# Hybrid delta-rule attention and windowed pooling layer with gated feed-forward

A Trainium2 kernel in Tile, and a series of changes to it. Each change is traced through the code, then its result is given.

The kernel runs 2,048 prompt tokens in four blocks of 512, with 64 sample tokens added to the first block. Projections use weights and activations split into a high and a low part. For each head, `Front` chains build decay and triangular factors in PSUM banks tagged `b0` to `b2`, `Head` chains carry the state `Sp` over the chunks, and `pool_group` chains compute windowed means. `out_proj` adds the residual and stores `x2d`, which the second phase reads back for the norm, the gated feed-forward and the final norm. Apart from the activation-table preload, instructions are first noted by `Machine`, which picks an issue order from modelled times, while the framework below it allocates slots by tag and adds the semaphores.

## The inputs

The reference program's inputs, by name, type and shape:

~~~text
x_prompt: float32 [1, 2048, 1024]
x_sample: float32 [1, 64, 1024]
state_conv: float32 [1, 1, 3, 1536]
state_delta: float32 [1, 1, 4, 128, 128]
state_pool: float32 [1, 1, 15, 512]
norm1_w: float32 [1, 1024]
w_in: float32 [1, 1024, 2568]
conv_w: float32 [1, 4, 1536]
a_log: float32 [1, 4]
dt_bias: float32 [1, 4]
onorm_w: float32 [1, 128]
pool_w: float32 [1, 4, 128, 128]
pool_scale: float32 [1, 512]
w_out: float32 [1, 1024, 1024]
norm2_w: float32 [1, 1024]
w_gate: float32 [1, 1024, 2816]
w_up: float32 [1, 1024, 2816]
w_down: float32 [1, 2816, 1024]
normf_w: float32 [1024]
~~~

## The kernel

This version passes the check below. Parts that the changes do not touch are left out, as marked.

~~~python
import collections
import heapq
from contextlib import ExitStack
import concourse.bass as bass
import concourse.tile as tile
from concourse import mybir
from concourse._compat import with_exitstack
F16 = mybir.dt.float16
BF16 = mybir.dt.bfloat16
F32 = mybir.dt.float32
F32R = mybir.dt.float32r
AF = mybir.ActivationFunctionType
ALU = mybir.AluOpType
PSUM = bass.MemoryType.PSUM
DRAM = bass.MemoryType.DRAM
P = 128
D = 1024
KT = D // P
SEQ = 2048
DEC = 64
NTOK = SEQ + DEC
C = 128
NF = 22
EPS = 1e-6
NH = 4
WIN = (2, 4, 8, 16)
HP = 15
PB = (512, 512, 512, 512)
NB = tuple(n + (DEC if j == 0 else 0) for j, n in enumerate(PB))
T0 = tuple(sum(NB[:j]) for j in range(len(NB)))
NBLK = len(PB)
MB = max(NB)
SO = PB[0] + 3
PSO = PB[0] + HP
# ... lines 35 to 37 left out
YX = PB[0] + 3 + DEC
PX = PB[0] + 2 * HP + DEC
SUBS2 = ((0, N2), (N2, N2))
FGROUPS = (4, 4, 2, 4, 4, 4)
SDOWN = (1, 2)
FW = ("11", "S1", "S2", "12", "S3", "S4", "22")
FH = ("11", "T1", "T2", "21", "T3", "22", "T4")
OUT_AFTER = 1
class Op:
    __slots__ = ("eng", "call", "rank", "occ", "lat", "ldw", "preds", "reads", "succs", "left", "ready", "start", "order", "size", "tiles", "store", "port", "kind")
class Machine:
    SYNC = {"tensor": 0.055, "vector": 0.033, "scalar": 0.033, "gpsimd": 0.08, "sync": 0.028}
    OWN = {"vector": 0.035, "scalar": 0.033, "gpsimd": 0.1}
    def __init__(self, nc):
        self.nc, self.ops, self.seen, self.boost, self.n = nc, [], {}, 0, 0
        self.tiles, self.slots, self.queue, self.parked, self.later, self.early = {}, {}, {}, {}, {}, 0
        self.free = {e: 0.0 for e in ("tensor", "vector", "scalar", "gpsimd", "sync")}
        self.last, self.at = None, 0.0
        self.busy = {"vector": 0.0, "gpsimd": 0.0}
        self.wire = 0.0
        self.gone = 0.0
        for e in self.free:
            setattr(self, e, Engine(self, e))
    @staticmethod
    def span(ap):
# ... lines 63 to 66 left out
        if ap.space == DRAM:
            W = t.shape[-1]
# ... lines 69 to 72 left out
        W = pat[0][0]
# ... lines 74 to 110 left out
    def tile(self, name, tag, bufs, early, behind):
        self.tiles[name] = [tag, False, 0, 0.0, early]
        if behind:
            self.slots.setdefault(tag, [])
            self.later[tag] = bufs
        else:
            self.slots.setdefault(tag, [0.0] * bufs)
        self.queue.setdefault(tag, collections.deque()).append(name)
# ... lines 119 to 159 left out
    def issue(self):
# ... lines 161 to 166 left out
        def free(op):
            for nm in op.tiles:
                if not self.tiles[nm][1]:
                    self.parked.setdefault(nm, []).append(op)
                    return serve(self.tiles[nm][0])
            heapq.heappush(wait[op.eng], (op.ready, op.order, op))
        def serve(tag):
            q = self.queue[tag]
            nm = next((nm for nm in (q if tag[1] == "mm" else list(q)[:1]) if nm in self.parked), None)
            if nm and self.slots[tag]:
                q.remove(nm)
                at, self.tiles[nm][1] = heapq.heappop(self.slots[tag]), True
                for op in self.parked.pop(nm):
                    op.ready = max(op.ready, at)
                    free(op)
                serve(tag)
# ... lines 183 to 197 left out
        while len(out) < len(ops):
            best = None
            for e in self.free:
                if ready[e]:
                    t = self.free[e]
                    if e == "sync":
                        t = max(t, self.wire - (BACKLOG if ready[e][0][0] < front + AHEAD_OPS else IDLE))
                        if wait[e]:
                            t = min(t, max(self.free[e], wait[e][0][0]))
                elif wait[e]:
                    t = max(self.free[e], wait[e][0][0])
                else:
                    continue
# ... lines 211 to 259 left out
    def run(self, op, t):
        op.start = t
        if op.eng == "tensor":
            free, kind = self.free["tensor"], op.kind
            if self.last == kind and op.ready <= free:
                op.start = max(t, self.at + op.ldw)
            elif kind == "r":
                if op.ready <= free:
                    op.start = max(op.ready, free - (0.028 if self.last == "h" else 0.081))
                op.occ, op.lat = op.occ + 0.087, op.lat + 0.087
            elif self.last == "h":
                op.occ, op.lat = op.occ + 0.054, op.lat + 0.054
            else:
                op.occ, op.lat = op.occ + 0.02, op.lat + 0.02
            self.at, self.last = op.start, kind
            self.free["tensor"] = op.start + op.occ
        elif op.eng == "sync":
            self.free["sync"] = t + op.occ
            self.wire = max(self.wire, t + op.occ) + op.size / (400e3 if op.size > 300000 else 320e3)
            op.lat = self.wire + 1.35 - t
        else:
            if op.port:
                other = "gpsimd" if op.eng == "vector" else "vector"
                more = min(max(self.busy[other] - t, 0.0), op.occ)
                op.occ, op.lat = op.occ + more, op.lat + more
                self.busy[op.eng] = t + op.occ
            self.free[op.eng] = t + op.occ
    def done(self, p, q):
        if p.eng == q.eng and p.eng != "sync":
            return p.start + (0.0 if p.eng == "tensor" else p.lat + self.OWN[p.eng] if id(p) in q.reads else p.occ)
        if p.eng == "tensor":
            return p.start + p.lat + MARGIN[q.eng]
        return p.start + p.lat + self.SYNC[q.eng] + MARGIN["sync" if p.eng == "sync" else q.eng]
class Engine:
    def __init__(self, machine, eng):
        self.machine, self.eng = machine, eng
    def __getattr__(self, name):
        return lambda *args, **kw: self.machine.note(self.eng, name, args, kw)
class Pool:
    def __init__(self, machine, pool, early=False, behind=False):
        self.machine, self.pool, self.early, self.behind = machine, pool, early, behind
    def tile(self, shape, dtype, tag, name=None, bufs=1):
        t = self.pool.tile(shape, dtype, tag=tag, name=name, bufs=bufs)
        self.machine.tile(t.tensor.name, (id(self.pool), tag), bufs, self.early, self.behind)
        return t
@with_exitstack
def hybrid_kernel(ctx, tc, a, o):
# ... lines 307 to 313 left out
    def cost(n, dt):
        clock["pe"] += n * (1.67e-3 if dt == F32 else 0.427e-3) + 0.005
    def mm(out, lhsT, rhs, start, stop, **kw):
        nc.tensor.matmul(out, lhsT, rhs, start=start, stop=stop, **kw)
        n = 1
        for d in out.shape[1:]:
            n *= d
        cost(n, rhs.dtype)
    def transpose(out, in_, identity):
        nc.tensor.transpose(out, in_, identity)
        cost(out.shape[-1], F16)
    class Chain:
        def __init__(self, gen, after=0.0, hot=False):
            self.gen, self.at, self.gate, self.done, self.hot = gen, clock["pe"] + after, None, False, hot
            chains.append(self)
# ... lines 329 to 341 left out
        def wait(self):
            drain(lambda: self.done)
        def finish(self):
            while not self.done:
                self.step()
        def runnable(self):
            if self.gate is not None and self.gate():
                self.gate = None
            return self.gate is None
    def pump():
        for c in list(chains):
            if c.runnable() and c.at <= clock["pe"]:
                c.step()
    def drain(until=lambda: False):
        while chains and not until():
            c = min((c for c in chains if c.runnable()), key=lambda c: c.at)
            if c.at > clock["pe"]:
                clock["lost"] = clock.get("lost", 0) + c.at - clock["pe"]
                clock["pe"] = c.at
            c.step()
    ctx.enter_context(tc.manual_schedule())
    tc.nc.scalar.preload_act_table_set("natural_log_exp_and_others")
    def pool(name, where=ctx, early=False, behind=False, **kw):
        return Pool(machine, where.enter_context(tc.tile_pool(name=name, bufs=1, **kw)), early, behind)
    cpool, wpool, opool = pool("cpool"), pool("wpool"), pool("opool")
    dpool = ctx.enter_context(tc.tile_pool(name="dpool", bufs=1, space=DRAM))
# ... lines 368 to 372 left out
    x2d = dpool.tile([KT, P, NTOK], F32, tag="x2d", name="x2d")
    wpd = dpool.tile([KT, P, 512], F32, tag="wpd", name="wpd")
    od = dpool.tile([KT, P, PB[-2]], F32, tag="od", name="od")
    wsd = {"win": dpool.tile([21, 2, P, 1024], F32, tag="wnd", name="wnd"),
           "wout": dpool.tile([KT, 2, P, 1024], F32, tag="wod", name="wod")}
    gsd = {nm: dpool.tile([NF, P, 1024], F32, tag=f"g{nm}", name=f"g{nm}") for nm in KEEP}
    hpd = dpool.tile([NB2, 7, 4, P, N2], F32, tag="hpd", name="hpd")
    def psmm(name):
        if banks:
            banks.append(banks.pop(0))
        tag, n = banks[-1] if banks else ("mm", PSM)
        return psp.tile([P, 512], F32, tag=tag, name=name, bufs=n)
    psg = psmm
    def bank(i, name):
        return psp.tile([P, 512], F32, tag=f"b{i}", name=name, bufs=1)
    x0 = [opool.tile([P, 4, NB[0]], F32, tag="op", name=f"x0_{i}", bufs=2) for i in range(2)]
    S0 = (0, NB[0] // 2), (NB[0] // 2, NB[0] // 2)
    CW = a["consts"].shape[1]
    consts = cp1.tile([P, CW], F32, tag="consts", name="consts")
    ones = cpool.tile([P, P], F32, tag="ones", name="ones")
    nc.vector.memset(ones, 1.0)
    idle = psmm("idle")
    for i in range(WARM):
        mm(idle[:, :P], ones, ones, start=True, stop=True)
    onesr = cpool.tile([P, P], F32R, tag="onesr", name="onesr")
    nc.vector.tensor_copy(onesr, ones)
    epsc = cpool.tile([P, 1], F32, tag="epsc", name="epsc")
    nc.vector.memset(epsc, EPS)
    onec = cpool.tile([P, 1], F32, tag="onec", name="onec")
    nc.vector.memset(onec, 1.0)
    qeps = cpool.tile([P, 1], F32, tag="qeps", name="qeps")
    nc.vector.memset(qeps, P * EPS * EPS)
    nw = cpool.tile([P, 3 * KT], F32, tag="nw", name="nw")
    nc.sync.dma_start(out=nw, in_=a["nw"])
    for lo, n in S0:
        for i in range(0, KT, 2):
            nc.sync.dma_start(out=x0[i // 4][:, i % 4 : i % 4 + 2, lo : lo + n],
                              in_=a["xT"][i : i + 2, :, lo : lo + n].rearrange("k p t -> p k t"))
    n1w, n2w, nfw = (nw[:, i * KT : (i + 1) * KT] for i in range(3))
    plan = []
    for j in range(NBLK):
        win = [("win", m) for m in range(21)]
        at = 5 + 4 * OUT_AFTER
        if j < NBLK - 1:
            plan += win[:at] + ([("wout", m) for m in range(KT)] if j else []) + win[at:]
        else:
# ... lines 419 to 424 left out
    def halves(b, gi):
        return ((0,), (1,)) if (b, gi) == (NB2 - 1, len(groups) - 1) else ((0, 1),)
    def plain(b, gi):
        return b not in SDOWN or len(halves(b, gi)) > 1
# ... lines 429 to 443 left out
    def wtiles(nm, second=False):
        pool, x = (wq["pool"], "2") if second else (wpool, "")
        at = state["at"]
        return (lambda: pool.tile([P, 512], F32, tag="wraw" + x, name=f"wr{nm}_{at}", bufs=3 if second else 4),
                lambda: pool.tile([P, 2, 512], F32R, tag="wsp" + x, name=f"ws{nm}_{at}", bufs=4))
    def wsplit(t, raw, n=512, eng=None):
        nc.scalar.copy(t[:, 0, :n], raw[:, :n])
        (eng or nc.vector).tensor_tensor(out=t[:, 1, :n], in0=raw[:, :n], in1=t[:, 0, :n].bitcast(F32), op=ALU.subtract)
# ... lines 452 to 496 left out
        def get(nm, src):
            raw[nm] = wtiles(nm)[0]()
            nc.sync.dma_start(out=raw[nm], in_=q[src])
# ... lines 500 to 541 left out
    def weights_ahead():
        while state["at"] < len(plan) and len(ready) < AHEAD + 1:
            if plan[state["at"]][0] in ("gu", "dn") and not wq:
                return
            prep()
    def weights(*key):
        weights_ahead()
        k, hl = ready.pop(0)
        assert k == key, (k, key)
        return hl
    def dense(ps, w, acts, lo, n, at=lambda k: (k // 4, k % 4), first=True, last=True):
        for i, (k, t) in enumerate(acts):
            wp, c = at(k)
            ks = slice(c * P, (c + 1) * P)
            for q, (wi, ai) in enumerate(((0, 0), (0, 1), (1, 0))):
                mm(ps[:, :n], w[wp][:, wi, ks], t[:, ai, lo : lo + n],
                   start=(first and i == 0 and q == 0), stop=(last and i == len(acts) - 1 and q == 2))
            pump()
    def product(nm, w, acts):
        ps = psg(nm)[:, :N2]
        for i, t in enumerate(acts):
            ks = slice(i * P, (i + 1) * P)
            for q, (wi, ai) in enumerate(((0, 0), (0, 1), (1, 0))):
                mm(ps, w[:, wi, ks], t[:, ai, :], start=(i == 0 and q == 0), stop=(i == len(acts) - 1 and q == 2))
            pump()
        return ps
    def split(dst, sl, src):
        nc.scalar.copy(dst[:, 0, sl], src)
        tt(dst[:, 1, sl], src, dst[:, 0, sl].bitcast(F32), ALU.subtract)
# ... lines 571 to 578 left out
            def segs(sample):
                if not self.dec:
                    return [(0, 0, self.PB, 0)]
                cut = S0[1][0]
                return [(0, 0, cut, 0), (1, 0, self.PB - cut, cut), (1, self.PB - cut, DEC, sample)]
# ... lines 584 to 586 left out
    def stream_x(src, nm, t0, tag="xs"):
        def get(k, lo, n):
            t = wpool.tile([P, 512], F32, tag=tag, name=f"{nm}{k}_{t0 + lo}", bufs=XBUFS[tag])
            nc.sync.dma_start(out=t[:, :n], in_=src[k, :, t0 + lo : t0 + lo + n])
            return t[:, :n]
        return get
    def rstd_pe(tag, r, src, subs, pool, ttag, tbufs):
        for lo, n in subs:
            rs = r[:, lo : lo + n]
            ps = psg(f"rp{tag}{lo}")
            for k in range(KT):
                sq = pool.tile([P, n], F32, tag=ttag, name=f"sq{k}{tag}{lo}", bufs=tbufs)
                act(sq[:, :n], src(k, lo, n), AF.Square)
                mm(ps[:, :n], ones, sq[:, :n], start=k == 0, stop=k == KT - 1)
            act(rs, ps[:, :n], AF.Ln, bias=epsc, scale=1.0 / D)
            act(rs, rs, AF.Exp, scale=-0.5)
            yield (lo, n)
    def colsum(ps, x, hi, lo):
        nc.scalar.copy(hi, x)
        tt(lo, x, hi.bitcast(F32), ALU.subtract)
        mm(ps, onesr, hi, start=True, stop=False)
        mm(ps, onesr, lo, start=False, stop=True)
    def rstd(tag, r, src, subs, pool, ttag, tbufs, eng):
        for lo, n in subs:
            rs = r[:, lo : lo + n]
            for k in range(KT):
                x = src(k, lo, n)
                if k == 0:
                    act(rs, x, AF.Square)
                else:
                    sq = pool.tile([P, n], F32, tag=ttag, name=f"sq{k}{tag}{lo}", bufs=tbufs)
                    act(sq[:, :n], x, AF.Square)
                    eng.tensor_tensor(out=rs, in0=rs, in1=sq[:, :n], op=ALU.add)
                yield LAT_STAT
            yield WAIT_STAT
            ps = psg(f"rp{tag}{lo}")
            colsum(ps[:, :n], rs, *(pool.tile([P, n], F32R, tag=ttag, name=f"{i}{tag}{lo}", bufs=tbufs) for i in ("hi", "lo")))
            act(rs, ps[:, :n], AF.Ln, bias=epsc, scale=1.0 / D)
            act(rs, rs, AF.Exp, scale=-0.5)
    def split4(four, sl, src):
        nc.scalar.copy(four[:, :, 0, sl], src)
        tt(four[:, :, 1, sl], src, four[:, :, 0, sl].bitcast(F32), ALU.subtract)
    from_x0 = lambda k, lo, n: x0[k // 4][:, k % 4, lo : lo + n]
    def norm_stats(B):
        if B.j == 1:
            B.r = wpool.tile([P, 512], F32, tag="xc", name="rn1", bufs=XBUFS["xc"])
        else:
            B.r = cpool.tile([P, TB2], F32, tag="r", name=f"rn{B.j}")
        if B.j == 0:
            for _ in rstd_pe("n1_0", B.r, from_x0, S0, gp, "ext", 4):
                pass
        else:
            Chain(rstd(f"n1_{B.j}", B.r, stream_x(a["xT"], "xa", B.t0), [(0, B.NB)], gp, "ext", 4, nc.gpsimd))
    def norm_apply(B):
        hh = [bp.tile([P, 4, 2, MB], F32R, tag=f"h{i}", name=f"h{i}_{B.j}") for i in range(2)]
# ... lines 642 to 661 left out
    def evict(B, dst, pp, p, b, n):
        if B.j == 0:
            lo = B.subs[p][0] + b
            tt(dst, pp[p][:, b : b + n], B.r[:, lo : lo + n], ALU.mult)
        else:
            nc.scalar.copy(dst, pp[p][:, b : b + n])
    def project(B, *ms):
        ws = [weights("win", m) for m in ms]
        out = [[bank("ok"[i], f"pp{m}_{i}") if m == B.j == 0 else psmm(f"pp{B.j}_{m}_{lo}")
# ... lines 671 to 678 left out
    def one_k(B, m, w, ps, k, sl):
        t, c = B.h[k][1], slice(k % 4 * P, k % 4 * P + P)
        if m:
            for q, (wi, ai) in enumerate(((0, 0), (0, 1), (1, 0))):
                mm(ps, w[:, wi, c], t[:, ai, sl], start=k == 0 and q == 0, stop=k == KT - 1 and q == 2)
        else:
            cross = (ps, w[:, 1, c], t[:, 1, sl], False, False)
            both = (ps, w[:, 0, c], t[:, 0, sl], k == 0, k == KT - 1)
            for x in (both, cross) if k == 0 else (cross, both):
                mm(*x)
    B = Block(0)
# ... lines 690 to 707 left out
    coef = cp1.tile([64, 1], F32, tag="coef", name="coef")
    act(coef, alog, AF.Exp)
    ts(coef, coef, -1.0, None, ALU.mult)
    selp = cp1.tile([P, 4, 1], F32R, tag="selp", name="selp")
    nc.vector.tensor_copy(selp, names["sel"].unsqueeze(2))
    seln = cp1.tile([P, 4, 1], F32R, tag="seln", name="seln")
    ts(seln, names["sel"].unsqueeze(2), -1.0, None, ALU.mult)
    lm_f = gp.tile([P, 2, 512], F32, tag="Yqk", name="lm_f", bufs=NY).rearrange("p i (l n) -> p (i l) n", n=P)
    nc.sync.dma_start(out=lm_f, in_=a["lmask"])
    lmask = cp1.tile([P, 7, P], F16, tag="lmask", name="lmask")
    nc.vector.tensor_copy(lmask, lm_f[:, :7])
    negm = cp1.tile([P, P], BF16, tag="negm", name="negm")
    nc.vector.tensor_copy(negm, lm_f[:, 7])
    negm2 = cp1.tile([P, P], BF16, tag="negm2", name="negm2")
    nc.vector.tensor_copy(negm2, lm_f[:, 7])
    nc.vector.memset(negm2[:DEC, DEC:], -1e30)
    id16 = cp1.tile([P, P], F16, tag="id16", name="id16")
    nc.vector.tensor_copy(id16, ident)
    idbf = cp1.tile([P, P], BF16, tag="idbf", name="idbf")
    nc.vector.tensor_copy(idbf, ident)
    chist = cp1.tile([P, 12, 3], F32, tag="chist", name="chist")
    nc.vector.memset(chist, 0.0)
    phist = cp1.tile([P, 4, HP], F32, tag="phist", name="phist")
    nc.vector.memset(phist, 0.0)
    Sp = cp1.tile([P, NH, P], F32, tag="Sp", name="Sp")
    nc.vector.memset(Sp, 0.0)
    def bc(t, nch, n):
        return t.unsqueeze(1).to_broadcast([t.shape[0], nch, n])
    fronts = []
    seqs = []
    class Front:
        def __init__(self, tag, B, h, Yqk, Yvz, c0):
            self.tag, self.B, self.h, self.Yqk, self.Yvz, self.c0 = tag, B, h, Yqk, Yvz, c0
            self.off = c0 * C
            self.i = len(fronts)
            self.levels = self.used = self.done = False
            fronts.append(self)
        def ps(self, name):
            return bank(self.i % NLEV, name)
        def before(self, n, what):
            return lambda: self.i < n or getattr(fronts[self.i - n], what)
        def chunk(self, i, c):
            Y, r = (self.Yqk, i) if i < 2 else (self.Yvz, 0)
            return Y[:, r, self.off + c * C : self.off + (c + 1) * C]
        def e(self, t):
            if self.h is None:
                return self.B.ECs[:, t]
            return self.B.EC[:, self.c0 : self.c0 + 2, 4 * t + self.h]
        def rowmm(self, ps, start):
            G = self.B.Ghl
            if self.h is None:
                for h in range(NH):
                    mm(ps[:, h * DEC : (h + 1) * DEC], selp[:, h, :].to_broadcast([P, P]), G[:, SO : SO + DEC],
                       start=start, stop=start or h == NH - 1)
            else:
                mm(ps[:, : 2 * C], selp[:, self.h, :].to_broadcast([P, P]), G[:, self.off : self.off + 2 * C],
                   start=start, stop=True)
        def negmm(self, ps):
            G = self.B.Ghl
            if self.h is None:
                for h in range(NH):
                    mm(ps[:, h * DEC : (h + 1) * DEC], G[:, SO : SO + P], seln[:, h, :].to_broadcast([P, DEC]),
                       start=False, stop=False)
            else:
                for c in range(2):
                    at = self.off + c * C
                    mm(ps[:, c * C : (c + 1) * C], G[:, at : at + C], seln[:, self.h, :].to_broadcast([P, C]),
                       start=False, stop=c == 1, skip_group_check=True)
        def all(self):
            tag, chunk = self.tag, self.chunk
            two = lambda ps: ps[:, : 2 * C].rearrange("p (c n) -> p c n", n=C)
            gt = lambda shape, dt, t, bufs, n="": gp.tile(shape, dt, tag=t, name=f"{t.split('_')[0]}{n}_{tag}", bufs=bufs)
            slot = self.i % NLEV
            lev = lambda dt, t, n="", shape=[P, 2, C], bufs=1: gt(shape, dt, f"{t}_{slot}", bufs, n)
            yield self.before(NOUT, "used")
            kn = self.kn = gt([P, 3, 2], F32, "kn", NOUT + 1)
            ktl = self.ktl = gt([P, 2, P], F32, "ktl", NOUT)
            ptr = self.ps(f"ptk_{tag}")
            for c in range(2):
# ... lines 787 to 791 left out
            act(kn[:, 2], kn[:, 2], AF.Ln, bias=epsc)
            act(kn[:, 0], kn[:, 2], AF.Exp, scale=0.5)
            act(kn[:, 1], kn[:, 2], AF.Exp, scale=-1.0)
            tt(kn[:, 1], kn[:, 1], self.e(1), ALU.mult)
            ts(kn[:, 2], kn[:, 1], -1.0, None, ALU.mult)
            yield self.before(NLEV, "levels")
            TV32 = lev(F32, "TV32", "", [P, 2, 2, C])
            gb = self.ps(f"gb_{tag}")
            self.rowmm(gb, True)
            EG = TV32[:, 0]
            act(EG, two(gb), AF.Exp)
            EL = self.EL = gt([P, NH if self.h is None else 2, 1], F32, "EL", NOUT)
            n = DEC if self.h is None else C
            nc.gpsimd.tensor_copy(EL, EG.rearrange("p c n -> p (c n)").rearrange("p (e n) -> p e n", n=n)[:, :, n - 1 : n])
            Qd = self.Qd = gt([P, 2, C], F32, "Qd", NOUT)
            tt(Qd, self.Yqk[:, 0, self.off : self.off + 2 * C].rearrange("p (c n) -> p c n", n=C), EG, ALU.mult)
            dd = gb if self.h is not None else self.ps(f"dd_{tag}")
            mm(dd[:, : 2 * C], idbf, bc(negm2 if self.h is None else negm, 2, C), start=dd is not gb, stop=False,
               skip_group_check=dd is gb)
            self.negmm(dd)
            if dd is not gb:
                self.rowmm(dd, False)
            Gam = self.QKG = gt([P, 2, C], F32, "Gam", NOUT)
            act(Gam, two(dd), AF.Exp)
            U = lev(F32, "Gst")
            nc.gpsimd.tensor_tensor(out=U, in0=Gam, in1=bc(ident, 2, C), op=ALU.subtract)
            yield LAT_G
            ps = self.ps(f"gr_{tag}")
# ... lines 820 to 823 left out
            for c in range(2):
                stt(U[:, c], v[:, c, 1, :], kn[:, 1, c : c + 1], U[:, c], ALU.mult, ALU.mult)
            tt(Gam, v[:, :, 0, :], Gam, ALU.mult)
            yield LAT_G
            TV = None
            nlev = n.bit_length() - 1
            for l in range(nlev):
# ... lines 831 to 850 left out
                TV = new
                yield LAT_TV
            T, V = TV32[:, 0], TV32[:, 1]
            F = lev(F32, "F")
# ... lines 855 to 866 left out
            X = self.X = gt([P, 2, C], F32, "X", NX)
# ... lines 868 to 880 left out
    class Head:
        def __init__(self, tag, B, h, Yqk, Yvz):
            self.tag, self.B, self.h, self.Yqk, self.Yvz = tag, B, h, Yqk, Yvz
            self.prior, self.done = seqs[-1] if seqs else None, False
            seqs.append(self)
            self.f = [Front(f"{tag}{i}", B, h, Yqk, Yvz, 2 * i) for i in range(1 if h is None else 2)]
            for i, f in enumerate(self.f):
                Chain(f.all(), LAT_SILU + 0.5 * i, True)
            Chain(self.all(), LAT_SILU, True)
        def norm(self, W, po, qsq):
            osq = gp.tile([P, 512], F32, tag="osq", name=f"osq_{self.tag}", bufs=2)
            act(osq[:, :W], po[:, :W], AF.Square)
            tt(osq[:, :W], osq[:, :W], qsq[:, :W], ALU.add)
            yield LAT_A
            ps = bank("k", f"os_{self.tag}")
            if seqs[-1] is self and self.B.j == NBLK - 1:
                mm(ps[:, :W], ones, osq[:, :W], start=True, stop=True)
            else:
                colsum(ps[:, :W], osq[:, :W], *(gp.tile([P, 512], F32R, tag="osh", name=f"os{i}_{self.tag}", bufs=2)[:, :W] for i in "hl"))
            act(osq[:, :W], ps[:, :W], AF.Ln, bias=qeps, scale=1.0 / P)
            act(osq[:, :W], osq[:, :W], AF.Exp, scale=-0.5)
            stt(osq[:, :W], po[:, :W], onw, osq[:, :W], ALU.mult, ALU.mult)
            nc.gpsimd.tensor_tensor(out=osq[:, :W], in0=osq[:, :W], in1=self.Yvz[:, 1, :W], op=ALU.mult)
            return osq
        def squares(self, W):
            qsq = gp.tile([P, 512], F32, tag="osq", name=f"qsq_{self.tag}", bufs=2)
            act(qsq[:, :W], self.Yqk[:, 0, :W], AF.Square, scale=P * EPS**0.5)
            return qsq
        def all(self):
            yield lambda: (self.prior is None or self.prior.done) and self.f[0].done
            yield from self.sample() if self.h is None else self.prompt()
            self.done = True
        def prompt(self):
            tag, h, B = self.tag, self.h, self.B
            S = Sp[:, h, :]
            po = bank("o", f"po_{tag}")
            qsq = self.squares(512)
            for f in self.f:
                yield lambda: f.done
                for c in range(2):
                    pk = bank("k", f"pk{c}_{f.tag}")
                    mm(pk[:, :P], f.chunk(1, c), S, start=True, stop=True)
                    rhs = gp.tile([P, P], F32, tag="rhs", name=f"rhs{c}_{f.tag}", bufs=2)
# ... lines 924 to 926 left out
                    vn = gp.tile([P, P], F32, tag="vn", name=f"vn{c}_{f.tag}", bufs=2)
# ... lines 928 to 942 left out
        def sample(self):
# ... lines 944 to 947 left out
            vnm = gp.tile([P, PX], F32, tag="ext", name=f"vnm_{tag}", bufs=4)[:, :512].rearrange(
# ... lines 949 to 952 left out
            rhs = [gp.tile([P, P], F32, tag="rhs", name=f"rhs{c}_{tag}", bufs=2) for c in range(2)]
# ... lines 954 to 975 left out
    def rows(B, pab):
        j, YW, nch = B.j, B.YW, B.nch
        Ghl = B.Ghl = gp.tile([P, SO + P], F32R, tag="Ghl", name=f"Ghl{j}", bufs=2)
        EC = B.EC = gp.tile([P, 4, 12], F32, tag="EC", name=f"EC{j}", bufs=2)
        xr = gp.tile([64, YX], F32, tag="w2", name=f"xr{j}", bufs=2)
        er = gp.tile([64, YX], F32, tag="w2", name=f"er{j}", bufs=2)
# ... lines 982 to 994 left out
        Rt = gp.tile([P, SO + P], F32, tag="w2", name=f"Rt{j}", bufs=2)
# ... lines 996 to 1012 left out
        if B.dec:
            ECs = B.ECs = cp1.tile([P, 3, 2], F32, tag="ECs", name="ECs")
# ... lines 1015 to 1020 left out
    stash = [wpool.tile([P, 512], F32, tag="xc", name=f"st{i}", bufs=XBUFS["xc"]).rearrange("p (i n) -> p i n", i=2) for i in range(2)]
    def silu(Yt, nm):
        E = gp.tile([P, SO + P], F32, tag="w2", name=f"E{nm}", bufs=2)[:, : Yt.shape[1]]
        act(E, Yt, AF.Exp, scale=-1.0)
        act(E, E, AF.Ln, bias=onec)
        act(E, E, AF.Exp, scale=-1.0)
        tt(Yt, Yt, E, ALU.mult)
    def head_project(B, h, first=None):
# ... lines 1029 to 1031 left out
        Yqk = gp.tile([P, 2, 512], F32, tag="Yqk", name=f"Yqk{j}_{h}", bufs=NY)
        Yvz = gp.tile([P, 2, 512], F32, tag="Yvz", name=f"Yvz{j}_{h}", bufs=NY)
        Yi = [Yqk[:, 0], Yqk[:, 1], Yvz[:, 0], Yvz[:, 1]]
        hs = slice(h * DEC, (h + 1) * DEC)
        Si = [stash[i // 2][:, i % 2, hs] for i in range(4)]
        for i in range(3):
            m = 4 * i + h
            ext = gp.tile([P, PX], F32, tag="ext", name=f"ext{j}_{m}", bufs=4)
            nc.gpsimd.tensor_copy(ext[:, 0:3], chist[:, m, :])
            if B.dec:
                nc.gpsimd.tensor_copy(ext[:, SO : SO + 3], schist[:, m, :])
            pp = first if first and i == 0 else project(B, 1 + 4 * h + i)
            for p, b, n, dst in B.segs:
                evict(B, ext[:, 3 + dst : 3 + dst + n], pp, p, b, n)
            nc.gpsimd.tensor_copy(chist[:, m, :], ext[:, B.PB : B.PB + 3])
            if B.dec:
                nc.gpsimd.tensor_copy(schist[:, m, :], ext[:, SO + DEC : SO + DEC + 3])
            for y, lo, n in [(Yi[i], 0, B.PB)] + ([(Si[i], SO, DEC)] if B.dec else []):
                act(y, ext[:, lo : lo + n], AF.Copy, scale=convw[:, m, 0:1])
                for t in range(1, 4):
                    stt(y, ext[:, lo + t : lo + t + n], convw[:, m, t : t + 1], y, ALU.mult, ALU.add)
        pp = project(B, 4 + 4 * h)
        for p, b, n, dst in B.segs:
# ... lines 1055 to 1057 left out
        out = [Head(f"p{j}_{h}_", B, h, Yqk, Yvz)]
        if B.dec and h == NH - 1:
            for i, Yt in enumerate(stash):
                silu(Yt.rearrange("p i n -> p (i n)"), f"s{i}")
            out.append(Head("s", B, None, *stash))
        return out
    def pool_group(B, g, pp):
        j, PW, win = B.j, B.PW, WIN[g]
        pe = gp.tile([P, PX], F32, tag="ext", name=f"pe{j}_{g}", bufs=4)
        nc.gpsimd.tensor_copy(pe[:, 0:HP], phist[:, g, :])
        if B.dec:
            nc.gpsimd.tensor_copy(pe[:, PSO : PSO + HP], sphist[:, g, :])
        for p, b, n, dst in B.psegs:
            evict(B, pe[:, HP + dst : HP + dst + n], pp, p, b, n)
        nc.gpsimd.tensor_copy(phist[:, g, :], pe[:, B.PB : B.PB + HP])
        if B.dec:
            nc.gpsimd.tensor_copy(sphist[:, g, :], pe[:, PSO + DEC : PSO + DEC + HP])
        cur, step = pe, 1
        while step < win:
            nx = gp.tile([P, PX], F32, tag="pw", name=f"pw{j}_{g}_{step}", bufs=2)
            lo = 2 * step - 1
            nc.gpsimd.tensor_tensor(out=nx[:, lo:PW], in0=cur[:, lo:PW], in1=cur[:, lo - step : PW - step],
                                    op=ALU.add)
            cur, step = nx, 2 * step
        dd = gp.tile([P, PX], F32, tag="pw", name=f"pd{j}_{g}", bufs=2)
        stt(dd[:, HP:PW], cur[:, HP:PW], 1.0 / win, pe[:, HP:PW], ALU.mult, ALU.subtract)
        if j == 0:
            tt(dd[:, HP : HP + 16], cur[:, HP : HP + 16], pcnt[:, g, :], ALU.mult)
            tt(dd[:, HP : HP + 16], dd[:, HP : HP + 16], pe[:, HP : HP + 16], ALU.subtract)
        yield 8.0
        if B.kept:
            nc.sync.dma_start(out=od[4 + g], in_=dd[:, HP:PW])
            return
        yield lambda: B.o is not None
        for s0, sn, dst in [(0, B.PB, 0)] + ([(B.PB, DEC, PSO)] if B.dec else []):
            split(B.o[4 + g], slice(s0, s0 + sn), dd[:, HP + dst : HP + dst + sn])
    def fold_pool():
        for g in range(4):
            ts(poolw[:, g, :], poolw[:, g, :], psc[:, g : g + 1], None, ALU.mult)
            for i in range(2):
                t = wpool.tile([P, 512], F32, tag="xs", name=f"fw{g}_{i}", bufs=XBUFS["xs"])
# ... lines 1099 to 1103 left out
                mm(ps, poolw[:, g, :], t, start=True, stop=True)
                nc.scalar.copy(t, ps)
                nc.sync.dma_start(out=wpd[sl, :, g * P : (g + 1) * P].rearrange("m p c -> p m c"), in_=t3)
                yield LAT_APPLY
    def new_o(B, pool=None, tag="op", bufs=2):
        four = [(pool or opool).tile([P, 4, 2, MB], F32R, tag=tag or f"h{k}", name=f"op{k}_{B.j}", bufs=bufs) for k in range(2)]
        B.o, B.o4 = [four[k // 4][:, k % 4] for k in range(KT)], four[0]
    def pools(B):
        for gs in ((0,), (1,), (2,), (3,)) if B.dec else ((0,), (1,), (2, 3)):
            pps = project(B, *(17 + g for g in gs))
            for g, pp in zip(gs, pps if len(gs) > 1 else (pps,)):
                B.pools.append(Chain(pool_group(B, g, pp)))
    def out_proj(B):
        acts = [(k, B.o[k]) for k in (4, 5, 6, 7, 0, 1, 2, 3)]
        first = 4 if B.kept else KT - 1
        late = [B.j - NBLK + 2] if B.j >= NBLK - 2 else []
        src = stream_x(a["xT"], "xc", B.t0, "xc")
        for ms in ((0, 1), *((m,) for m in range(2, KT))) if B.kept or B.j == NBLK - 1 else ((m,) for m in range(KT)):
            ws = [weights("wout", m, *late) for m in ms]
            for lo, n in B.subs:
                xs = [src(m, lo, n) for m in ms]
                pss = [psmm(f"pz{B.j}_{m}_{lo}") for m in ms]
                for part in (acts[:first], acts[first:]) if len(ms) > 1 else (acts,):
                    for w, ps in zip(ws, pss):
                        dense(ps, w, part, lo, n, first=part[0] is acts[0], last=part[-1] is acts[-1])
                for m, x, ps in zip(ms, xs, pss):
                    tt(x, ps[:, :n], x, ALU.add)
                    nc.sync.dma_start(out=x2d[m, :, B.t0 + lo : B.t0 + lo + n], in_=x)
    def stats2(b, pool, tag, tbufs):
        r = cpool.tile([P, TB2], F32, tag="r", name=f"r{b}")
        src = stream_x(x2d, f"xd{b}_", TB2 * b)
        yield from rstd(f"n2_{b}", r, src, SUBS2, pool, tag, tbufs, nc.gpsimd)
        yield 4.0
        gt = nc.gpsimd.tensor_tensor
        def put(nm, k, t):
            nc.sync.dma_start(out=hpd[b, FH.index(nm), k], in_=t)
        def get(k, i):
            t = src(k, N2 * i, N2)
            stt(t, t, n2w[:, k : k + 1], r[:, N2 * i : N2 * i + N2], ALU.mult, ALU.mult)
            return t
        def new(nm, k):
            return wpool.tile([P, 512], F32, tag="xs", name=f"x{nm}{k}_{b}", bufs=XBUFS["xs"])[:, :N2]
# ... lines 1146 to 1208 left out
    def load_h(b, names):
        for nm in names:
            for k in range(4):
                t = hq[nm][k]
                if "pool" in wq:
                    raw = wq["pool"].tile([P, N2], F32, tag="t", name=f"xh{nm}{k}_{b}", bufs=TB)
                else:
                    raw = wpool.tile([P, 512], F32, tag="xs", name=f"xh{nm}{k}_{b}", bufs=XBUFS["xs"])[:, :N2]
# ... lines 1217 to 1225 left out
    for k in (4, 5, 6, 7, 0, 1, 2, 3):
        t = wpool.tile([P, 512], F32, tag="xc", name=f"od{k}", bufs=XBUFS["xc"])
# ... lines 1228 to 1232 left out
    hA = [bp.tile([P, 6, 2, N2], F32R, tag=f"h{i}", name=f"hA{i}") for i in range(2)]
# ... lines 1234 to 1236 left out
    drain(lambda: all(g.done for g in B.heads) and all(c.done for c in B.pools))
    out_proj(B)
    drain()
    for nm, t in (("cprompt", chist), ("pprompt", phist), ("csamp", schist), ("psamp", sphist)):
        nc.sync.dma_start(out=o[nm].rearrange("m p t -> p m t"), in_=t)
    for nm, t in (("dprompt", Sp), ("dsamp", Ss)):
        nc.sync.dma_start(out=o[nm].rearrange("h k v -> k h v"), in_=t)
    p1.close()
    f2 = pool("f2", behind=True)
    wq["pool"] = f2
    banks += [("mm", PSM), ("bk", 1), ("mm", PSM), ("bo", 1), ("mm", PSM)] + [(f"b{i}", 1) for i in range(NLEV)]
    for nm in FH[3:]:
        t = f2.tile([P, 4, 2, N2], F32R, tag=f"h{nm}", name=f"hB{nm}")
# ... lines 1250 to 1252 left out
    def new_y(b):
        ys = [f2.tile([P, 2, N2], F32, tag=f"y{m}", name=f"y{m}_{b}") for m in range(KT)]
        for m, y in enumerate(ys):
            nc.sync.dma_start(out=y, in_=x2d[m, :, b * TB2 : (b + 1) * TB2].rearrange("p (s n) -> p s n", n=N2))
        return ys
    def final_norm(b, ys):
        for i in range(2):
            rf = cpool.tile([P, TB2], F32, tag="r", name=f"rf{b}_{i}")
            src = lambda k, *_: ys[k][:, i]
            yield from rstd(f"nf{b}_{i}_", rf, src, [(0, N2)], f2, "t", TB, nc.gpsimd)
            for k in range(KT):
                put_y(b, ys, k, i, rf)
                yield LAT_STAT
    def put_y(b, ys, k, i, rf):
        y = ys[k][:, i]
        lo = b * TB2 + i * N2
        stt(y, y, nfw[:, k : k + 1], rf[:, :N2], ALU.mult, ALU.mult)
        nc.sync.dma_start(out=o["yT"][k, :, lo : lo + N2], in_=y)
# ... lines 1271 to 1290 left out
    def tmp(nm):
        return f2.tile([P, N2], F32, tag="t", name=nm, bufs=TB)
    def hurry(what, *args):
        machine.boost = HURRY
        what(*args)
        machine.boost = 0
    def by_half(n):
        return [(k, wi, 0) for k in range(n) for wi in (0, 1)] + [(k, 0, 1) for k in range(n)]
    def gate_up(b, f):
        w = weights("gu", f)
        tag = f"{b}_{f}"
        raw = f2.tile([P, 2, N2], F32, tag="hr", name=f"hr{tag}", bufs=3)
        def add(ps, nw, nh, first=False):
            for n, (i, wi, ai) in enumerate(by_half(4)):
                mm(ps, w[nw][:, wi, i * P : (i + 1) * P], hq[nh][i][:, ai, :], start=first and n == 0, stop=n == 11,
                   skip_group_check=not first)
                if n % 3 == 2:
                    pump()
        def sigmoid(e, x):
            act(e, x, AF.Exp, scale=-1.0)
            act(e, e, AF.Ln, bias=onec)
            act(e, e, AF.Exp, scale=-1.0)
        def finish(i, g, u):
            e = raw[:, i]
            tt(e, e, g, ALU.mult)
            tt(e, e, u, ALU.mult)
            if b not in SDOWN:
                split(h3t[f % 6], slice(i * N2, (i + 1) * N2), e)
# ... lines 1319 to 1353 left out
    def factors(b, f, u, v):
        t = opool.tile([P, 13, N2], F32R, tag="op", name=f"hq{b}_{f}", bufs=2)
        low = f2.tile([P, N2], F32R, tag="h7", name=f"h7{b}_{f}", bufs=2)
        t = {nm: (t[:, 2 * i], t[:, 2 * i + 1] if i < 6 else low) for i, nm in enumerate(FH)}
        def split(nm, x):
            hi, lo = t[nm]
            nc.scalar.copy(hi, x)
            tt(lo, x, hi.bitcast(F32), ALU.subtract)
# ... lines 1362 to 1388 left out
    six = [opool.tile([P, 3, 2, TB2], F32R, tag="op", name=f"h3_{i}", bufs=2) for i in range(2)]
    h3t = [six[i // 3][:, i % 3] for i in range(6)]
    h3, ys = {}, {}
    def between(b):
        if b >= 0:
            yield from final_norm(b, ys.pop(b))
        ys[b + 1] = new_y(b + 1)
        if b + 2 < NB2:
            yield from stats2(b + 2, f2, "t", TB)
    for op in order:
        b = op[1]
        if op[0] == "gu":
# ... lines 1401 to 1406 left out
            if b in SDOWN:
                gi = max(g for g, (f0, G) in enumerate(groups) if f0 <= f)
                if plain(b, gi):
                    if f == groups[gi][0] or f == groups[gi][0] + 2:
                        two = opool.tile([P, 2, 2, TB2], F32R, tag="op", name=f"h3l{f}", bufs=2)
# ... lines 1412 to 1419 left out
        else:
# ... lines 1421 to 1426 left out
            for which in halves(b, op[2]) if plain(b, op[2]) else ():
# ... lines 1428 to 1430 left out
                down(b, op[2], hs, ys[b], which, done)
            if op[2] == len(groups) - 1 and b + 1 < NB2:
                nxt = Chain(between(b))
    drain()
    machine.issue()
AHEAD = 3
WARM = 12
PSM = 3
BOOST = 100000
HOLD = 0.4, 3.0
BACKLOG, IDLE, AHEAD_OPS = 4.0, 0.0, 400
MARGIN = {"tensor": 0.25, "vector": 0.1, "scalar": 0.1, "gpsimd": 0.1, "sync": 2.0}
NY, NLEV, NOUT, NX = 3, 3, 3, 2
XBUFS = {"xs": 4, "xc": 3}
LAT_A = 1.5
LAT_D = 1.5
LAT_F = 1.2
LAT_TV = 2.0
LAT_G = 4.53
LAT_SILU = 7.08
LAT_STAT = 1.63
LAT_APPLY = 1.69
TB = 7
LATER = 1
HURRY = 400
KEEP = ("11", "S1", "S2", "12", "S3", "S4", "22")
HOT_ROWS = BOOST
HPOOL = (0, 1, 2, 3)
LAT_LOAD = 0.6
WAIT_STAT = 8.46
CONSTS = (("ident", 128), ("convw", 48), ("onw", 1), ("psc", 4), ("pcnt", 64), ("poolw", 512), ("sgn", 1),
          ("dtb", 1), ("alog", 1), ("sel12", 12), ("sel", 4), ("sconv", 36), ("spool", 60), ("sdelta", 512))
def _layout(inp):
# ... lines 1464 to 1468 left out
    xa = np.concatenate([xp[: PB[0]], xs, xp[PB[0] :]], axis=0)
    r["xT"] = xa.T.reshape(KT, P, NTOK)
    col = lambda w: w.reshape(-1, P).T
    r["nw"] = np.concatenate([col(g["norm1_w"][0]), col(g["norm2_w"][0]), col(g["normf_w"])], axis=1)
    w = g["w_in"][0]
    def tiles(w):
        K, M = w.shape
        return w.reshape(K // P, P, M // P, P).transpose(2, 1, 0, 3).reshape(M // P, P, K)
# ... lines 1477 to 1531 left out
_OUTS = {
# ... lines 1533 to 1536 left out
def kernel(**inputs):
# ... lines 1538 to 1543 left out
    for name, v in lay.items():
        arrays[f"in_{name}_dram"] = v
        a[name] = nc.dram_tensor(f"in_{name}_dram", v.shape, mybir.dt.from_np(v.dtype), kind="ExternalInput").ap()
    for name, shape in _OUTS.items():
        o[name] = nc.dram_tensor(f"out_{name}_dram", shape, F32, kind="ExternalOutput").ap()
# ... lines 1549 to 1559 left out
~~~

## The check

Each version is built for the chip and then run in the instruction-level simulator with its race detector on. The run must end, and the outputs must be finite and agree with the reference within bounds. A version can fail by a data race (a PSUM bank conflict among them), a semaphore race, a deadlock, NaN or inf, wrong values, a read of memory that it has not written, or a refusal by the build. The simulator fills memory that was never written with NaN and refuses most reads of bytes that still belong to an earlier tile. Tile gives a tile its slot at its first write; tiles of one tag take their slots in the order in which the code first writes them, while other ready work may be reordered; a deadlock over slots is found when the kernel is built.

## Change 1, to the kernel above

~~~diff
--- before.py
+++ after.py
@@ -275,7 +275,7 @@
             self.free["tensor"] = op.start + op.occ
         elif op.eng == "sync":
             self.free["sync"] = t + op.occ
-            self.wire = max(self.wire, t + op.occ) + op.size / (400e3 if op.size > 300000 else 320e3)
+            self.wire = max(self.wire, t + op.occ) + op.size / (320e3 if op.size < 300000 else 300e3 if op.store else 400e3)
             op.lat = self.wire + 1.35 - t
         else:
             if op.port:
@@ -805,12 +805,10 @@
             nc.gpsimd.tensor_copy(EL, EG.rearrange("p c n -> p (c n)").rearrange("p (e n) -> p e n", n=n)[:, :, n - 1 : n])
             Qd = self.Qd = gt([P, 2, C], F32, "Qd", NOUT)
             tt(Qd, self.Yqk[:, 0, self.off : self.off + 2 * C].rearrange("p (c n) -> p c n", n=C), EG, ALU.mult)
-            dd = gb if self.h is not None else self.ps(f"dd_{tag}")
-            mm(dd[:, : 2 * C], idbf, bc(negm2 if self.h is None else negm, 2, C), start=dd is not gb, stop=False,
-               skip_group_check=dd is gb)
+            dd = self.ps(f"dd_{tag}")
+            mm(dd[:, : 2 * C], idbf, bc(negm2 if self.h is None else negm, 2, C), start=True, stop=False)
             self.negmm(dd)
-            if dd is not gb:
-                self.rowmm(dd, False)
+            self.rowmm(dd, False)
             Gam = self.QKG = gt([P, 2, C], F32, "Gam", NOUT)
             act(Gam, two(dd), AF.Exp)
             U = lev(F32, "Gst")
@@ -893,10 +891,7 @@
             tt(osq[:, :W], osq[:, :W], qsq[:, :W], ALU.add)
             yield LAT_A
             ps = bank("k", f"os_{self.tag}")
-            if seqs[-1] is self and self.B.j == NBLK - 1:
-                mm(ps[:, :W], ones, osq[:, :W], start=True, stop=True)
-            else:
-                colsum(ps[:, :W], osq[:, :W], *(gp.tile([P, 512], F32R, tag="osh", name=f"os{i}_{self.tag}", bufs=2)[:, :W] for i in "hl"))
+            mm(ps[:, :W], ones, osq[:, :W], start=True, stop=True)
             act(osq[:, :W], ps[:, :W], AF.Ln, bias=qeps, scale=1.0 / P)
             act(osq[:, :W], osq[:, :W], AF.Exp, scale=-0.5)
             stt(osq[:, :W], po[:, :W], onw, osq[:, :W], ALU.mult, ALU.mult)
~~~

The change gives every `Front` a separate PSUM tile `dd` for the decay sum, always uses the plain `ones` matmul in `Head.norm`, and alters the modelled DMA time of large stores. Two things are to be checked: whether `rowmm(dd, False)` adds onto `dd` in every column after the stop in `negmm`, and whether `gb` has its last reader before `dd` takes the same one-buffer bank tag.

For a prompt head the `idbf` matmul now has `start=True, stop=False` over `dd[:, : 2 * C]`, 256 columns. It clears the bank's written bits and sets those of the 256 columns. `negmm` adds two pieces of 128 columns, the second with `stop=c == 1`, both with `skip_group_check=True`; `rowmm(dd, False)` follows with `stop=True`. The PSUM page of the Trainium skill states that the stop flag has no observable effect and that bits stay set until the next starting matmul there. `rowmm` has `start=False`, so it adds in all 256 columns.

`gb` is written by `rowmm(gb, True)` and read by `act(EG, two(gb), AF.Exp)`; `EL` and `Qd` read `EG` in SBUF. `dd` follows with the same tag and `bufs=1`, so its first matmul waits for that activation, and `Gam` reads `dd`. One slot suffices.

In `norm`, `ones` sums the whole fp32 `osq` instead of its two parts. The store rate moves modelled times and with them at most the issue order, for which the framework adds the semaphores.

Verdict: it passes the check.

Result: the version passed the check.

## Change 2, to the kernel above

~~~diff
--- before.py
+++ after.py
@@ -275,7 +275,7 @@
             self.free["tensor"] = op.start + op.occ
         elif op.eng == "sync":
             self.free["sync"] = t + op.occ
-            self.wire = max(self.wire, t + op.occ) + op.size / (400e3 if op.size > 300000 else 320e3)
+            self.wire = max(self.wire, t + op.occ) + op.size / (320e3 if op.size < 300000 else 400e3)
             op.lat = self.wire + 1.35 - t
         else:
             if op.port:
@@ -753,21 +753,21 @@
             if self.h is None:
                 return self.B.ECs[:, t]
             return self.B.EC[:, self.c0 : self.c0 + 2, 4 * t + self.h]
-        def rowmm(self, ps, start):
+        def rowmm(self, ps):
             G = self.B.Ghl
             if self.h is None:
                 for h in range(NH):
                     mm(ps[:, h * DEC : (h + 1) * DEC], selp[:, h, :].to_broadcast([P, P]), G[:, SO : SO + DEC],
-                       start=start, stop=start or h == NH - 1)
+                       start=True, stop=True)
             else:
                 mm(ps[:, : 2 * C], selp[:, self.h, :].to_broadcast([P, P]), G[:, self.off : self.off + 2 * C],
-                   start=start, stop=True)
+                   start=True, stop=True)
         def negmm(self, ps):
             G = self.B.Ghl
             if self.h is None:
                 for h in range(NH):
                     mm(ps[:, h * DEC : (h + 1) * DEC], G[:, SO : SO + P], seln[:, h, :].to_broadcast([P, DEC]),
-                       start=False, stop=False)
+                       start=False, stop=h == NH - 1, skip_group_check=True)
             else:
                 for c in range(2):
                     at = self.off + c * C
@@ -797,7 +797,7 @@
             yield self.before(NLEV, "levels")
             TV32 = lev(F32, "TV32", "", [P, 2, 2, C])
             gb = self.ps(f"gb_{tag}")
-            self.rowmm(gb, True)
+            self.rowmm(gb)
             EG = TV32[:, 0]
             act(EG, two(gb), AF.Exp)
             EL = self.EL = gt([P, NH if self.h is None else 2, 1], F32, "EL", NOUT)
@@ -805,14 +805,11 @@
             nc.gpsimd.tensor_copy(EL, EG.rearrange("p c n -> p (c n)").rearrange("p (e n) -> p e n", n=n)[:, :, n - 1 : n])
             Qd = self.Qd = gt([P, 2, C], F32, "Qd", NOUT)
             tt(Qd, self.Yqk[:, 0, self.off : self.off + 2 * C].rearrange("p (c n) -> p c n", n=C), EG, ALU.mult)
-            dd = gb if self.h is not None else self.ps(f"dd_{tag}")
-            mm(dd[:, : 2 * C], idbf, bc(negm2 if self.h is None else negm, 2, C), start=dd is not gb, stop=False,
-               skip_group_check=dd is gb)
-            self.negmm(dd)
-            if dd is not gb:
-                self.rowmm(dd, False)
+            mm(gb[:, : 2 * C], idbf, bc(negm2 if self.h is None else negm, 2, C), start=False, stop=False,
+               skip_group_check=True)
+            self.negmm(gb)
             Gam = self.QKG = gt([P, 2, C], F32, "Gam", NOUT)
-            act(Gam, two(dd), AF.Exp)
+            act(Gam, two(gb), AF.Exp)
             U = lev(F32, "Gst")
             nc.gpsimd.tensor_tensor(out=U, in0=Gam, in1=bc(ident, 2, C), op=ALU.subtract)
             yield LAT_G
@@ -1440,7 +1437,7 @@
 HOLD = 0.4, 3.0
 BACKLOG, IDLE, AHEAD_OPS = 4.0, 0.0, 400
 MARGIN = {"tensor": 0.25, "vector": 0.1, "scalar": 0.1, "gpsimd": 0.1, "sync": 2.0}
-NY, NLEV, NOUT, NX = 3, 3, 3, 2
+NY, NLEV, NOUT, NX = 3, 3, 3, 3
 XBUFS = {"xs": 4, "xc": 3}
 LAT_A = 1.5
 LAT_D = 1.5
~~~

The change accumulates the decay sum into `gb` for the sample `Front` too, drops `dd` and the `start` argument of `rowmm`, raises `NX` to 3, and adjusts the DMA model. Two things are to be checked: whether the written bits of `gb` are set in all `NH * DEC` columns when the `idbf` matmul accumulates after `rowmm`, and whether SBUF has room for the third `X` and `vtk` buffers.

For the sample front `rowmm` issues four matmuls into `gb`, each on 64 columns and each with `start=True`. The PSUM page of the Trainium skill says that a starting matmul clears the written bits of the whole 2 KiB bank on the quadrants it writes, and leaves the data. After the fourth, only columns 192 to 255 have their bits set. `EG` still reads right data, but the `idbf` matmul with `start=False` overwrites columns 0 to 191 and adds only in the last 64. `skip_group_check=True` lets this through.

The third `X` and `vtk` buffers add 2 × 128 × 4 = 1,024 bytes per partition each and change no value.

For three heads the exponent is then the mask minus G, without the row term that kept it at or below zero. `coef` is negative, so minus G is positive and grows along the 64 tokens. `act(Gam, two(gb), AF.Exp)` grows large as minus G does, most at the last positions; `U` takes the large values from `Gam`, and the `F16` level tiles of front `s0` take them from `U` and can leave the range of `F16`.

Verdict: it produces NaN or inf.

Result: the version produced NaN or inf.

~~~text
NonfiniteError: Um0_s0_817 has 5 nonfinite elements, 0.0152587890625%
~~~

## Change 3, to the kernel above

~~~diff
--- before.py
+++ after.py
@@ -275,7 +275,7 @@
             self.free["tensor"] = op.start + op.occ
         elif op.eng == "sync":
             self.free["sync"] = t + op.occ
-            self.wire = max(self.wire, t + op.occ) + op.size / (400e3 if op.size > 300000 else 320e3)
+            self.wire = max(self.wire, t + op.occ) + op.size / (320e3 if op.size < 300000 else 400e3)
             op.lat = self.wire + 1.35 - t
         else:
             if op.port:
@@ -753,21 +753,21 @@
             if self.h is None:
                 return self.B.ECs[:, t]
             return self.B.EC[:, self.c0 : self.c0 + 2, 4 * t + self.h]
-        def rowmm(self, ps, start):
+        def rowmm(self, ps):
             G = self.B.Ghl
             if self.h is None:
                 for h in range(NH):
                     mm(ps[:, h * DEC : (h + 1) * DEC], selp[:, h, :].to_broadcast([P, P]), G[:, SO : SO + DEC],
-                       start=start, stop=start or h == NH - 1)
+                       start=True, stop=True)
             else:
                 mm(ps[:, : 2 * C], selp[:, self.h, :].to_broadcast([P, P]), G[:, self.off : self.off + 2 * C],
-                   start=start, stop=True)
+                   start=True, stop=True)
         def negmm(self, ps):
             G = self.B.Ghl
             if self.h is None:
                 for h in range(NH):
                     mm(ps[:, h * DEC : (h + 1) * DEC], G[:, SO : SO + P], seln[:, h, :].to_broadcast([P, DEC]),
-                       start=False, stop=False)
+                       start=False, stop=h == NH - 1, skip_group_check=True)
             else:
                 for c in range(2):
                     at = self.off + c * C
@@ -797,7 +797,7 @@
             yield self.before(NLEV, "levels")
             TV32 = lev(F32, "TV32", "", [P, 2, 2, C])
             gb = self.ps(f"gb_{tag}")
-            self.rowmm(gb, True)
+            self.rowmm(gb)
             EG = TV32[:, 0]
             act(EG, two(gb), AF.Exp)
             EL = self.EL = gt([P, NH if self.h is None else 2, 1], F32, "EL", NOUT)
@@ -805,14 +805,11 @@
             nc.gpsimd.tensor_copy(EL, EG.rearrange("p c n -> p (c n)").rearrange("p (e n) -> p e n", n=n)[:, :, n - 1 : n])
             Qd = self.Qd = gt([P, 2, C], F32, "Qd", NOUT)
             tt(Qd, self.Yqk[:, 0, self.off : self.off + 2 * C].rearrange("p (c n) -> p c n", n=C), EG, ALU.mult)
-            dd = gb if self.h is not None else self.ps(f"dd_{tag}")
-            mm(dd[:, : 2 * C], idbf, bc(negm2 if self.h is None else negm, 2, C), start=dd is not gb, stop=False,
-               skip_group_check=dd is gb)
-            self.negmm(dd)
-            if dd is not gb:
-                self.rowmm(dd, False)
+            mm(gb[:, : 2 * C], idbf, bc(negm2 if self.h is None else negm, 2, C), start=False, stop=False,
+               skip_group_check=True)
+            self.negmm(gb)
             Gam = self.QKG = gt([P, 2, C], F32, "Gam", NOUT)
-            act(Gam, two(dd), AF.Exp)
+            act(Gam, two(gb), AF.Exp)
             U = lev(F32, "Gst")
             nc.gpsimd.tensor_tensor(out=U, in0=Gam, in1=bc(ident, 2, C), op=ALU.subtract)
             yield LAT_G
@@ -1440,7 +1437,7 @@
 HOLD = 0.4, 3.0
 BACKLOG, IDLE, AHEAD_OPS = 4.0, 0.0, 400
 MARGIN = {"tensor": 0.25, "vector": 0.1, "scalar": 0.1, "gpsimd": 0.1, "sync": 2.0}
-NY, NLEV, NOUT, NX = 3, 3, 3, 2
+NY, NLEV, NOUT, NX = 3, 3, 4, 2
 XBUFS = {"xs": 4, "xc": 3}
 LAT_A = 1.5
 LAT_D = 1.5
~~~

The change makes the sample `Front` accumulate its decay sum in `gb` like the prompt fronts, removing `dd` and the `start` argument of `rowmm`, raises `NOUT` to 4, and adjusts the DMA model. Two things are to be checked: whether all four heads' columns of `gb` still have their written bits set when the `idbf` matmul accumulates, and whether SBUF holds the added `NOUT` buffers.

With `self.h is None`, `rowmm` loops over `NH` = 4 heads, writing `ps[:, h * DEC : (h + 1) * DEC]` with `start=True` each time. All four slices lie in one 2 KiB bank. By the PSUM page of the Trainium skill, each start clears the written bits of the whole bank on the quadrants written, without touching data. When the loop ends, heads 0, 1 and 2 have clear bits and only head 3's 64 columns are set. The `idbf` matmul, `start=False` over 256 columns, therefore replaces the row sums of three heads by the mask; `negmm` then sets nothing right, adding minus G to it.

`NOUT` of 4 adds one buffer each of `ktl`, `Qd` and `Gam`, 1,024 bytes per partition apiece, with 32 each for `kn` and `EL`, padded. These bytes alter no value.

G falls along the tokens, since `coef` is negative, so minus G is positive where the mask lets it through. `act(Gam, two(gb), AF.Exp)` grows large as minus G does, late in the sample, `U` inherits the large values, and the sample front's `F16` level tiles take them from `U` and can leave the range of `F16`.

Verdict: it produces NaN or inf.

Result: the version produced NaN or inf.

~~~text
NonfiniteError: the PE array's copy of I-7581's weights has 5 nonfinite elements, 0.030517578125%
~~~
